# A change to a kernel

A Trainium2 kernel in Tile for eight cores. Each change is traced through the code before it is run; then its result is given, and at the end why.

## The inputs

From the reference program:

~~~python
D_MODEL = 1024
BATCH = 1
SEQ = 512
DEPTH = 2
N_A_LAYERS = DEPTH // 2
N_B_LAYERS = DEPTH - N_A_LAYERS
GDN_HEADS = 8
GDN_DK = 128
GDN_DV = 128
GDN_QK_WIDTH = GDN_HEADS * GDN_DK
GDN_V_WIDTH = GDN_HEADS * GDN_DV
GDN_CONV = 4
GDN_CHUNK = 64
GDN_IN_WIDTH = 2 * GDN_QK_WIDTH + 2 * GDN_V_WIDTH + 2 * GDN_HEADS
FOX_HEADS = 16
FOX_HD = 64
FOX_WIDTH = FOX_HEADS * FOX_HD
FOX_QBLOCK = 128
KV_WIDTH = 2 * FOX_WIDTH + FOX_HEADS
D_FF = int(math.ceil(8 * D_MODEL / 3 / 256) * 256)
RMS_EPS = 1e-6
kernel_name = "yoco_gdn_fox_hybrid"
_drawn_inputs = setup_float32
def setup_float32(seed: int = 0) -> dict:
    key = jax.random.key(0)
    ks = jax.random.split(key, 20)
    f32 = jnp.float32
    def w(k, shape, fan_in):
        return jax.random.normal(k, shape, f32) * (fan_in ** -0.5)
    def gain(k, shape):
        return 1.0 + 0.1 * jax.random.normal(k, shape, f32)
    x = jax.random.normal(ks[0], (BATCH, SEQ, D_MODEL), f32)
    a_init = jax.random.uniform(ks[9], (N_A_LAYERS, GDN_HEADS), f32, 1.0, 16.0)
    dt = jnp.exp(jax.random.uniform(ks[10], (N_A_LAYERS, GDN_HEADS), f32, math.log(1e-3), math.log(0.1)))
    return {
        "x": x,
        "pre_mix_norm": gain(ks[1], (DEPTH, D_MODEL)),
        "post_mix_norm": gain(ks[2], (DEPTH, D_MODEL)),
        "pre_ffn_norm": gain(ks[3], (DEPTH, D_MODEL)),
        "post_ffn_norm": gain(ks[4], (DEPTH, D_MODEL)),
        "w_ffn_in": w(ks[5], (DEPTH, D_MODEL, 2 * D_FF), D_MODEL),
        "w_ffn_out": w(ks[6], (DEPTH, D_FF, D_MODEL), D_FF),
        "gdn_w_in": w(ks[7], (N_A_LAYERS, D_MODEL, GDN_IN_WIDTH), D_MODEL),
        "gdn_conv": w(ks[8], (N_A_LAYERS, GDN_CONV, 2 * GDN_QK_WIDTH + GDN_V_WIDTH), GDN_CONV),
        "gdn_a_log": jnp.log(a_init),
        "gdn_dt_bias": dt + jnp.log(-jnp.expm1(-dt)),
        "gdn_out_norm": gain(ks[11], (N_A_LAYERS, GDN_DV)),
        "gdn_w_out": w(ks[12], (N_A_LAYERS, GDN_V_WIDTH, D_MODEL), GDN_V_WIDTH),
        "kv_norm": gain(ks[13], (D_MODEL,)),
        "w_kv": w(ks[14], (D_MODEL, KV_WIDTH), D_MODEL),
        "b_forget": 2.0 + 0.5 * jax.random.normal(ks[15], (FOX_HEADS,), f32),
        "fox_w_q": w(ks[16], (N_B_LAYERS, D_MODEL, FOX_WIDTH), D_MODEL),
        "fox_w_o": w(ks[17], (N_B_LAYERS, FOX_WIDTH, D_MODEL), FOX_WIDTH),
    }
def setup_float32(seed=0):
    import zlib
    import numpy as np
    out = dict(_drawn_inputs(seed))
    spreads = {}
    factors = {}
    for name, (base, spread) in spreads.items():
        noise = np.random.default_rng([zlib.crc32(name.encode()), seed]).standard_normal(out[name].shape)
        drawn = base * np.exp(spread * noise) if base else spread * noise
        out[name] = __import__('jax').numpy.asarray(drawn.astype(out[name].dtype))
    for name, factor in factors.items():
        out[name] = (out[name] * factor).astype(out[name].dtype)
    return out
def setup_inputs():
    return {k: jnp.asarray(v).astype(jnp.bfloat16) for k, v in setup_float32(0).items()}
~~~

## The kernel

This version passes the check below. Parts that the changes do not touch are left out, as marked.

~~~python
import math
import ml_dtypes
import numpy as np
import concourse.bass as bass
from concourse import mybir
CORES = [list(range(8))]
ALU = mybir.AluOpType
DepClass = mybir.DependencyClass
ACTF = mybir.ActivationFunctionType
AX = mybir.AxisListType.X
BF = mybir.dt.bfloat16
F32 = mybir.dt.float32
EPS = 1e-6
NEG = -1e30
LEVELS = [1, 2, 4, 8, 16, 32, 64]
OWN = 6
SPL = 22 - OWN
def input_shard_spec():
    eight = ("core_a", "core_b", "hbm")
    return {
        "gdn_a_log": (None, eight),
        "gdn_dt_bias": (None, eight),
    }
def _constants():
    a = np.arange(128)[:, None]
    b = np.arange(128)[None, :]
    cols = [np.where(b > a, -NEG, 0.0), np.where(a > b, NEG, 0.0)]
    for s in LEVELS:
        n = np.arange(64)[None, :] // s
        cols.append(np.where((a // (2 * s) == n) & ((a // s) % 2 == 1), -1.0, 0.0))
    cols.append(np.where(a == 2 * np.arange(64)[None, :], -1.0, 0.0))
    cols.append((a <= b) * 1.0)
    return np.eye(128).astype(ml_dtypes.bfloat16), np.concatenate(cols, axis=1).astype(ml_dtypes.bfloat16)
def kernel(tc, ins, outs):
    nc = tc.nc
    out = outs[0]
    PE, V, S, G, Q = nc.tensor, nc.vector, nc.scalar, nc.gpsimd, nc.sync
# ... lines 38 to 40 left out
    NB = cb_np.shape[1]
    with tc.sbuf_pool(name="sb", bufs=1) as pool, tc.sbuf_pool(name="wk", bufs=2) as work, tc.sbuf_pool(name="one", bufs=1) as one, tc.psum_pool(name="pa", bufs=4) as pa, tc.psum_pool(name="pb", bufs=4) as pb:
        def sb(name, shape, dt=BF):
            return pool.tile(shape, dt, name=name)
        def wk(tag, shape, dt=BF):
            return work.tile(shape, dt, name=tag, tag=tag)
        turn = [0]
        def bank(which=None, bf=False):
            if which is None:
                which = turn[0]
                turn[0] ^= 1
            shape, dt = ([128, 1024], BF) if bf else ([128, 512], F32)
            return (pb.tile(shape, dt, name="psb", tag="psb") if which else pa.tile(shape, dt, name="psa", tag="psa"))
        def bankb(which=None):
            return bank(which, True)
# ... lines 56 to 66 left out
        wqkvz = one.tile([128, 8, 512], BF, name="wqkvz", tag="gu1")
        def load_w(j):
            Q.dma_start(out=wqkvz[:, :, j * 128:(j + 1) * 128], in_=win[:, :, bass.ds(pid * 128 + j * 1024, 128)])
# ... lines 70 to 110 left out
        def fin(l):
            return ins["w_ffn_in"][l].rearrange("(k p) c -> p k c", p=128)
        def load_gu_own(l, pieces=((0, 0, 8), (1, 0, 8))):
            if pieces[0][1] == 0 and pieces[0][0] == 0:
                wl[l].guo = one.tile([128, 8, 2, 128 * OWN], BF, name="guo%d" % l, tag="guo")
            return [Q.dma_start(out=wl[l].guo[:, a:b, j], in_=fin(l)[:, a:b, j * 2816 + 128 * SPL:(j + 1) * 2816]) for j, a, b in pieces]
        def load_gu(l, js=(0, 1)):
            if 0 in js:
                wl[l].gu = one.tile([128, 8, 512], BF, name="gu%d" % l, tag="gu%d" % l)
            return [Q.dma_start(out=wl[l].gu[:, :, j * 256:(j + 1) * 256], in_=fin(l)[:, :, bass.ds(pid * 256 + j * 2816, 256)]) for j in js]
        def load_w2_own(l, b0=0, b1=OWN):
            if b0 == 0:
                wl[l].w2o = one.tile([128, OWN, 1024], BF, name="w2o%d" % l, tag="w2o")
            return [Q.dma_start(out=wl[l].w2o[:, b0:b1], in_=ins["w_ffn_out"][l][128 * (SPL + b0):128 * (SPL + b1)].rearrange("(k p) c -> p k c", p=128))]
        def load_w2(l):
            wl[l].w2 = one.tile([128, 2, 1024], BF, name="w2_%d" % l, tag="w2_%d" % l)
            return [Q.dma_start(out=wl[l].w2[:], in_=ins["w_ffn_out"][l][bass.ds(pid * 256, 256)].rearrange("(k p) c -> p k c", p=128))]
        load_gu_own(0)
        wout = one.tile([128, 8, 1024], BF, name="wout", tag="wo")
        Q.dma_start(out=wout[:], in_=ins["gdn_w_out"][0].rearrange("(k p) c -> p k c", p=128))
        load_gu(0, (0,))
        def order(after, before, cls=DepClass.NoSync):
            tc.add_manual_dep(after.ins, before.ins.name, mybir.DependencyInfo(cls, mybir.DependencyReason.DATA), reason="order")
        def gate(loads, inst):
            for i in loads:
                order(i, inst, DepClass.Sync)
        acts, tables = [], []
        def act(*a, **kw):
            i = S.activation(*a, **kw)
            if tables:
                order(i, tables[-1])
            acts.append(i)
            return i
        def table(name):
            t = S.preload_act_table_set(name)
            for i in acts:
                order(t, i)
            if tables:
                order(t, tables[-1])
            acts.clear()
            tables.append(t)
        LNEXP, SILU = "natural_log_exp_and_others", "silu_and_others"
# ... lines 153 to 166 left out
        def nbc(i):
            return normf[:, i * 8:i * 8 + 8].unsqueeze(2).to_broadcast([128, 8, 64])
        PRE_MIX, POST_MIX, PRE_FFN, POST_FFN, KVN = 0, 2, 4, 6, 8
        def v3(t):
            return t[:].rearrange("p (k t) -> p k t", k=8)
        def ch(i):
            return slice(i * 128, (i + 1) * 128)
        def all_gather(dst, src, pattern="R p k t -> S p k (R t)"):
            with tc.collective(replica_groups=CORES, shared_outs=[dst], sems=1) as cc:
                (s,) = cc.sems
                inc = cc.remote_dma_broadcast_einops(dst, src, remote_sem=s, repeat=pattern)
                cc.wait_inc(s, inc, acquire=[dst])
        def all_to_all(dst, src):
            with tc.collective(replica_groups=CORES, shared_outs=[dst], sems=1) as cc:
                (s,) = cc.sems
                inc = cc.remote_dma_broadcast_einops(dst, src, remote_sem=s, rearrange="R p S f -> S p R f")
                cc.wait_inc(s, inc, acquire=[dst])
        def tok3(ap):
            return ap.rearrange("p (r t) -> p r t", r=8)
        def half(t, s, which):
            return t.rearrange("p (n two s) -> p n two s", two=2, s=s)[:, :, which, :]
        def ns(ap, s):
            return ap.rearrange("p (n s) -> p n s", s=s)
        def bc128(c):
            return c.to_broadcast([128, 128])
        def colb(c):
            return c.unsqueeze(2).to_broadcast([128, 4, 128])
        EQ = 128.0 * 128.0 * EPS
        EQH = float(np.float32(EQ).astype(ml_dtypes.bfloat16))
# ... lines 196 to 204 left out
        def warm(n):
            for _ in range(n):
                w_ = bank(1)
                PE.matmul(w_[:], zz[:, 0:128], zz[:], start=True, stop=True)
        manual = tc.manual_schedule(engines={mybir.EngineType.PE, mybir.EngineType.Activation, mybir.EngineType.DVE})
        manual.__enter__()
        junk = [one.tile([128, 512], BF, name="junk%d" % i, tag="fs%d" % (3 + i)) for i in range(2)]
# ... lines 212 to 218 left out
        T = [sb("T%d" % i, [128, 256]) for i in range(2)]
        X = [sb("X%d" % i, [128, 256]) for i in range(2)]
# ... lines 221 to 223 left out
        def stats_a(b):
            act(junk[0][:], xs[:, b, 0:512], ACTF.Square, accum_out=ssx[:, 0, b:b + 1])
        def stats_v(b, i=1):
            c_ = slice(512 * i, 512 * i + 512)
            V.tensor_tensor_reduce(junk[1][:], xs[:, b, c_], xs[:, b, c_], 1.0, 0.0, ALU.mult, ALU.add, ssx[:, i, b:b + 1])
        def stats(b):
            stats_a(b)
            stats_v(b)
        def evac_v(hf, tps):
            for k in range(4):
                V.tensor_scalar(hA[:, k, hf * 256:hf * 256 + 256], tps[0][:, k * 256:k * 256 + 256], normf[:, k:k + 1], None, ALU.mult)
        def evac_a(hf, tps):
            for k in range(4, 8):
                act(hA[:, k, hf * 256:hf * 256 + 256], tps[1][:, (k - 4) * 256:(k - 3) * 256], ACTF.Copy, scale=normf[:, k:k + 1])
# ... lines 238 to 240 left out
        def xpose_b(b, tps):
            for k in range(8):
                c0 = (k % 4) * 256 + (b % 2) * 128
                PE.transpose(tps[k // 4][:, c0:c0 + 128], xs[:, b, ch(k)], ident)
        rr = ssx[:, 2, :]
        def rscale(hf):
            h_ = slice(2 * hf, 2 * hf + 2)
            V.tensor_tensor(rr[:, h_], ssx[:, 0, h_], ssx[:, 1, h_], ALU.add)
        def rexp(hf):
            h_ = slice(2 * hf, 2 * hf + 2)
            act(rr[:, h_], rr[:, h_], ACTF.Ln, bias=eps, scale=1.0 / 1024)
            act(rr[:, h_], rr[:, h_], ACTF.Exp, scale=-0.5)
        def rrow(hf):
            p_ = bank(1)
            for i in range(2):
                PE.matmul(p_[:, ch(i)], bc128(rr[:, 2 * hf + i:2 * hf + i + 1]), identf, start=True, stop=True)
            return p_
# ... lines 258 to 282 left out
        def kproj(hf):
            for k in range(8):
                PE.matmul(kps[hf][:, 0:256], wqkvz[:, k, ch(1)], hA[:, k, hs[hf]], start=(k == 0), stop=(k == 7))
        ba = bank(1)
        def bamm(js):
            for j in js:
                for k in range(8):
                    PE.matmul(ba[:, 2 * j:2 * j + 2], hA[:, k, ch(j)], wba[:, k, :], start=(k == 0), stop=(k == 7))
# ... lines 291 to 320 left out
        def conv(j, which):
            p_ = bank(which)
            for i in range(4):
                PE.matmul(p_[:], cdiag[:, 4 * j + i, :], cpad[:, j, i:i + 512], start=(i == 0), stop=(i == 3))
            return p_
        def convh(hf):
            p_ = bank(0)
            for i in range(4):
                PE.matmul(p_[:, 0:256], cdiag[:, 4 + i, :], cpad[:, 1, i + 256 * hf:i + 256 * hf + 256], start=(i == 0), stop=(i == 3))
            return p_
        def sig1(src, n, w=512):
            sg_[n] = (wk("sg_e", [128, 512], F32)[:, 0:w], wk("sg_s", [128, 512])[:, 0:w])
            act(sg_[n][0], src, ACTF.Exp, scale=-1.0)
        def sig2(n, j=None):
            c = slice(None) if j is None else hs[j]
            act(sg_[n][0][:, c], sg_[n][0][:, c], ACTF.Ln, bias=1.0)
        def sig3(n, j=None):
            c = slice(None) if j is None else hs[j]
            act(sg_[n][1][:, c], sg_[n][0][:, c], ACTF.Exp, scale=-1.0)
        ck = sb("cv1", [128, 512])
        sqk = wk("sq", [128, 512])
        U = sb("U", [128, 512])
        decT = sb("decT", [128, 512])
        def kmul(hf, cv):
            V.tensor_tensor(ck[:, hs[hf]], cv[:, 0:256], sg_["k%d" % hf][1], ALU.mult)
            V.tensor_tensor(sqk[:, hs[hf]], ck[:, hs[hf]], ck[:, hs[hf]], ALU.mult)
        def kss_pe(hf):
            for c in range(2 * hf, 2 * hf + 2):
                PE.matmul(kss[:, c:c + 1], sqk[:, ch(c)], onesb[:, 0:1], start=True, stop=True)
        def bias_of(hf):
            c_ = slice(2 * hf, 2 * hf + 2)
            act(l2[:, c_], kss[:, c_], ACTF.Ln, bias=eps)
        def bias_dve(hf):
            c_ = slice(2 * hf, 2 * hf + 2)
            V.tensor_tensor(bj[:, c_], t1[:, c_], l2[:, c_], ALU.subtract)
        def kk_pe(hf):
            p_ = bank(0)
            for i in range(2):
                c_ = ch(2 * hf + i)
                PE.matmul(p_[:, ch(i)], ck[:, c_], ck[:, c_], start=True, stop=True)
            return p_
        def u_of(hf, p_):
            V.tensor_tensor(U[:, hs[hf]], p_[:, 0:256], decT[:, hs[hf]], ALU.mult)
        def grow_pe(src, hf, which):
            p_ = bank(which)
            for i in range(2):
                PE.matmul(p_[:, ch(i)], bc128(src[:, 2 * hf + i:2 * hf + i + 1]), identf, start=True, stop=False)
                PE.matmul(p_[:, ch(i)], ident, maskB, start=False, stop=True)
            return p_
        def dec_of(dst, p_, hf):
            for i in range(2):
                act(dst[:, ch(2 * hf + i)], p_[:, ch(i)], ACTF.Exp, bias=bj[:, 2 * hf + i:2 * hf + i + 1])
        def proj(j, which):
            p_ = bank(which)
            def mms(ks):
                for k in ks:
                    PE.matmul(p_[:], wqkvz[:, k, ch(j)], hA[:, k, :], start=(k == 0), stop=(k == 7))
            return p_, mms
# ... lines 379 to 429 left out
        def stepA_pe(li, j):
            s = LEVELS[li]
            wp = wps[j] = bank(0)
            for i in range(2):
                r_ = half(ident if s == 1 else T[j][:, ch(i)], s, 0)
                PE.matmul(ns(wp[:, i * 64:(i + 1) * 64], s), U[:, ch(2 * j + i)], r_, start=True, stop=True)
        def stepA_dve(li, j):
            s = LEVELS[li]
            wp = wps[j]
            if s == 1:
                w1 = w1s[j] = wk("w1", [128, 128])
                V.tensor_tensor(w1[:].rearrange("p (i c) -> p i c", i=2), wp[:, 0:128].rearrange("p (i c) -> p i c", i=2),
                                lmask[0].unsqueeze(1).to_broadcast([128, 2, 64]), ALU.mult)
                return
            V.tensor_tensor(half(Ws[j][li - 1][:], s, 0).rearrange("p (i n) s -> p i n s", i=2), wp[:, 0:128].rearrange("p (i n s) -> p i n s", i=2, s=s),
                            ns(lmask[li], s).unsqueeze(1).to_broadcast([128, 2, 64 // s, s]), ALU.mult)
        def stepX1(j):
            x1 = wk("x1", [128, 128])
            G.tensor_tensor(x1[:].rearrange("p (i c) -> p i c", i=2), half(U[:, 256 * j:256 * j + 256], 1, 1).rearrange("p (i n) o -> p i (n o)", i=2),
                            m1t.unsqueeze(1).to_broadcast([128, 2, 64]), ALU.mult)
            G.tensor_tensor(half(X[j][:], 1, 1), half(X[j][:], 1, 1), x1[:].unsqueeze(2), ALU.add)
        uts = {}
        def stepB(li, j):
            s = LEVELS[li]
            W, Xj = Ws[j][li - 1], X[j]
            if s != 64:
                uts[j] = bank(0)
                for i in range(2):
                    PE.matmul(ns(uts[j][:, i * 64:(i + 1) * 64], s), Xj[:, ch(i)], half(W[:, ch(i)], s, 0), start=True, stop=True)
            ux = bank(0)
            for i in range(2):
                PE.matmul(ns(ux[:, i * 64:(i + 1) * 64], s), W[:, ch(i)], half(Xj[:, ch(i)], s, 1), start=True, stop=False)
                PE.matmul(ns(ux[:, i * 64:(i + 1) * 64], s), ident, half(Xj[:, ch(i)], s, 1), start=False, stop=True)
            act(half(Xj[:], s, 1), ns(ux[:, 0:128], s), ACTF.Copy)
        def stepT(li, j):
            s = LEVELS[li]
            if s == 1:
                V.tensor_tensor(half(T[j][:], 1, 0), half(T[j][:], 1, 0), w1s[j][:].unsqueeze(2), ALU.add)
            elif s != 64:
                V.tensor_tensor(half(T[j][:], s, 0), half(T[j][:], s, 0), ns(uts[j][:, 0:128], s), ALU.add)
# ... lines 470 to 473 left out
        zs = one.tile([128, 512], BF, name="zs", tag="sa0")
        gz = one.tile([128, 512], BF, name="gz", tag="sa1")
        cq = one.tile([128, 512], BF, name="cv0", tag="sa2")
        vT = one.tile([128, 512], BF, name="cv2", tag="sa3")
        qd = sb("qd", [128, 512])
        aqk = sb("aqk", [128, 512])
        def f_smalls():
            V.tensor_tensor(ekd, gps[:, 4:8], bj, ALU.add)
            act(egl, gps[:, 4:8], ACTF.Exp)
            act(ekd, ekd, ACTF.Exp)
            act(eG, Gc, ACTF.Exp)
            act(rkv, l2, ACTF.Exp, scale=0.5)
            V.tensor_copy(ghl[:, 0, :], Gc)
            V.tensor_tensor(ghl[:, 1, :], Gc, ghl[:, 0, :], ALU.subtract)
        def f_cqalloc():
            h["cq"] = bank(1)
        def f_cq(a, b):
            def f():
                for i in range(a, b):
                    PE.matmul(h["cq"][:], cdiag[:, i, :], cpad[:, 0, i:i + 512], start=(i == 0), stop=(i == 3))
            return f
        def f_cpv(i):
            def f():
                V.tensor_tensor(cpad[:, 2, 3 + 256 * i:259 + 256 * i], vproj[:, 256 * i:256 * i + 256], rsb[:, 256 * i:256 * i + 256], ALU.mult)
            return f
        def part(fn, i):
            return lambda: fn(ch(i))
        def f_grow2(a, b):
            def f():
                if a == 0:
                    h["g2"] = bank(1)
                for i in range(a, b):
                    for q_ in range(2):
                        PE.matmul(h["g2"][:, ch(i)], bc128(ghl[:, q_, i:i + 1]), ident, start=(q_ == 0), stop=(q_ == 1))
            return f
        def f_eGr():
            act(eGr[:], h["g2"][:], ACTF.Exp)
        def f_qmul(s_):
            V.tensor_tensor(cq[:, s_], h["cq"][:, s_], sg_["q"][1][:, s_], ALU.mult)
        def f_qd():
            h["sqq"] = wk("sq", [128, 512])
            G.tensor_tensor(qd[:], cq[:], eGr[:], ALU.mult)
            G.tensor_tensor(h["sqq"][:], cq[:], cq[:], ALU.mult)
        def f_qk():
            h["qk"] = bank(1)
            for i in range(4):
                PE.matmul(h["qk"][:, ch(i)], ck[:, ch(i)], cq[:, ch(i)], start=True, stop=True)
        def f_aqk(j):
            V.tensor_tensor(aqk[:, hs[j]], h["qk"][:, hs[j]], decT[:, hs[j]], ALU.mult)
        def f_ktp():
            h["ktp"] = bankb(1)
            for i in range(4):
                PE.transpose(h["ktp"][:, ch(i)], ck[:, ch(i)], ident)
        def k3():
            return h["ktp"][:, 0:512].rearrange("p (i d) -> p i d", i=4)
        k3t = sb("k3t", [128, 512])
        def f_k3():
            act(k3t[:], h["ktp"][:, 0:512], ACTF.Copy)
            kv = k3t[:].rearrange("p (i d) -> p i d", i=4)
            G.tensor_tensor(kd[:], kv, colb(ekd), ALU.mult)
            G.tensor_tensor(rhs[:, :, 0:128], kv, colb(eG), ALU.mult)
        def f_cv(a, b):
            def f():
                if a == 0:
                    h["cv"] = bank(1)
                for i in range(a, b):
                    PE.matmul(h["cv"][:], cdiag[:, 8 + i, :], cpad[:, 2, i:i + 512], start=(i == 0), stop=(i == 3))
            return f
        def f_vmul(s_):
            V.tensor_tensor(vT[:, s_], h["cv"][:, s_], sg_["v"][1][:, s_], ALU.mult)
        def f_vtp():
            h["vtp"] = bankb(1)
            for i in range(4):
                PE.transpose(h["vtp"][:, ch(i)], vT[:, ch(i)], ident)
        def f_rhsv(a, b):
            def f():
                for i in range(a, b):
                    act(rhs[:, i, 128:256], h["vtp"][:, ch(i)], ACTF.Copy, scale=rkv[:, i:i + 1])
            return f
        def f_z(a, b):
            def f():
                if a == 0:
                    h["z"] = proj(3, 1)
                h["z"][1](range(a, b))
            return f
        def f_zs(j):
            return lambda: V.tensor_tensor(zs[:, hs[j]], h["z"][0][:, hs[j]], rsb[:, hs[j]], ALU.mult)
        def f_gz():
            G.tensor_tensor(gz[:], zs[:], sg_["z"][1], ALU.mult)
        def f_q(a, b):
            def f():
                h["qp"][1](range(a, b))
            return f
        def f_cpq(s_):
            V.tensor_tensor(cpad[:, 0, 3 + s_.start:3 + s_.stop], h["qp"][0][:, s_], rsb[:, s_], ALU.mult)
        bff = sb("bff", [128, 16], F32)
        def f_foxw():
            for t, o in ((wk_, 64), (wf_, 64), (wq_, 8), (wv_, 64)):
                yield G.tensor_tensor(t[:], t[:], normf[:, o:o + 8].unsqueeze(2).to_broadcast([128, 8, t.shape[2]]), ALU.mult)
        def f_cpqh(i):
            return lambda: f_cpq(slice(256 * i, 256 * i + 256))
# ... lines 575 to 632 left out
        def run(tab, key):
            for f in tab.get(key, []):
                f()
# ... lines 636 to 673 left out
        MT = sb("MT", [128, 2, 128])
# ... lines 675 to 677 left out
        def wu_of(j):
            for i in range(2):
                p_ = bank(0)
                PE.matmul(p_[:, 0:256], X[j][:, ch(i)], rhs[:, 2 * j + i, :], start=True, stop=True)
                if i == 1:
                    V.tensor_copy(wu[:, 2 * j + i, :], p_[:, 0:256])
                else:
                    act(wu[:, 2 * j + i, :], p_[:, 0:256], ACTF.Copy)
        def state(i):
            sp = bank(1)
            PE.matmul(sp[:, 0:128], kd[:, i, :], wu[:, i, 128:256], start=True, stop=(i == 0))
            if i > 0:
                PE.matmul(sp[:, 0:128], MT[:, i - 1, :], St[i - 1][:], start=False, stop=True)
            s_ = sb("St%d" % i, [128, 128])
            act(s_[:], sp[:, 0:128], ACTF.Copy)
            St[i] = s_
        def mt(j):
            c = 1 + j
            mp = bank(0)
            PE.matmul(mp[:, 0:128], wu[:, c, 0:128], kd[:, c, :], start=True, stop=True)
            V.scalar_tensor_tensor(MT[:, j, :], ident, egl[:, c:c + 1], mp[:, 0:128], ALU.mult, ALU.subtract)
        def qeff(lo, hi):
            qp = bank(1)
            for i in range(lo, hi):
                PE.matmul(qp[:, ch(i)], wu[:, i, 0:128], aqk[:, ch(i)], start=True, stop=True)
            V.tensor_tensor(qe[:, 128 * lo:128 * hi], qd[:, 128 * lo:128 * hi], qp[:, 128 * lo:128 * hi], ALU.subtract)
        def outs_a(j):
            op = bank(1)
            for i in range(2 * j, 2 * j + 2):
                o_ = slice((i - 2 * j) * 128, (i - 2 * j) * 128 + 128)
                PE.matmul(op[:, o_], wu[:, i, 128:256], aqk[:, ch(i)], start=True, stop=(i == 0))
                if i > 0:
                    PE.matmul(op[:, o_], St[i - 1][:], qe[:, ch(i)], start=False, stop=True)
            act(sqo[:, 256 * j:256 * j + 256], op[:, 0:256], ACTF.Square)
            return op
        def ssum(j):
            PE.matmul(ssp[j][:, 0:256], onesb, sqo[:, 256 * j:256 * j + 256], start=False, stop=True)
        def outs_m(j, op):
            gs = slice(256 * j, 256 * j + 256)
            V.scalar_tensor_tensor(om[:, gs], op[:, 0:256], onf, gz[:, gs], ALU.mult, ALU.mult)
        def warmz():
            w_ = bank(0)
            PE.matmul(w_[:], zz[:, 0:128], zz[:], start=True, stop=True)
        sg_["z"] = (wk("sg_e", [128, 512], F32), wk("sg_s", [128, 512]))
        def sigz(j):
            act(sg_["z"][0][:, hs[j]], zs[:, hs[j]], ACTF.Exp, scale=-1.0)
# ... lines 724 to 774 left out
        def warm_on(src, n):
            ws = []
            for _ in range(n):
                w_ = bank()
                ws.append(PE.matmul(w_[:], zz[:, 0:128], src, start=True, stop=True))
            return ws
        SEGS = [(0, 6), (6, 2)]
        def out_proj(o_, w_, name, loads=None):
            oall = sb(name, [128, 8, 64])
            all_to_all(oall[:], v3(o_))
            ws = warm_on(o_[:], 5)
            if loads:
                gate(loads(), ws[0])
            segs = []
            for c0, n in SEGS:
                p_ = bank()
                for c in range(c0, c0 + n):
                    for h in range(8):
                        PE.matmul(p_[:, (c - c0) * 64:(c - c0 + 1) * 64], w_[:, h, c * 128:(c + 1) * 128], oall[:, h, :], start=(h == 0), stop=(h == 7))
                segs.append((p_, c0, n))
            return segs
        def sumsq(segs, extra=None):
            ss = bank()
            for t, c0, n in segs:
                sq = wk("sq", [128, 512])
                act(sq[:, 0:n * 64], t[:, 0:n * 64], ACTF.Square)
                if extra:
                    extra(t, c0, n)
                for k in range(n):
                    PE.matmul(ss[:, 0:64], onesb, sq[:, k * 64:(k + 1) * 64], start=(c0 + k == 0), stop=(c0 + k == 7))
            return ss
        def scaled(dst, segs, w):
            for t, c0, n in segs:
                V.tensor_tensor(dst[:, c0 * 64:(c0 + n) * 64].rearrange("p (k t) -> p k t", k=n), t[:, 0:n * 64].rearrange("p (k t) -> p k t", k=n),
                                w[:, c0:c0 + n].unsqueeze(2).to_broadcast([128, n, 64]), ALU.mult)
        def rs_of(ss, out_, dt):
            ln = wk("ln64", [128, 65], F32)[:, 0:64]
            act(ln[:], ss[:, 0:64], ACTF.Ln, bias=eps, scale=1.0 / 1024)
            act(out_, ln[:], ACTF.Exp, scale=-0.5)
        def b64(t, n=8):
            return t.unsqueeze(1).to_broadcast([128, n, 64])
        def wbc(t):
            return t.unsqueeze(2).to_broadcast([128, 8, 64])
        def nw(i):
            return normf[:, i * 8:i * 8 + 8]
        class Next:
            pass
        def chain(xin, xw0, segs, wpost, wboth, name, early=False, own=None):
# ... lines 823 to 833 left out
            R = 81 if early else 64
            rgt = one.tile([128, 648], F32, name="rg", tag="rg")
# ... lines 836 to 848 left out
            def send_r(r_):
                incs.append(cc.remote_dma_broadcast_einops(n.rg, r_, remote_sem=cc.sems[len(parts)], repeat="R p t -> S p R t"))
# ... lines 851 to 886 left out
            def add():
                V.tensor_tensor(v3(fwp), v3(fwp), b64(rs[:]), ALU.mult)
                V.tensor_tensor(n.x[:], fwp[:], xin[:], ALU.add)
# ... lines 890 to 892 left out
            def finish():
                if not early:
                    ss2 = sumsq([(n.x, 0, 8)])
                    r_ = wk("rown", [128, 81], F32)[:, 0:64]
                    rs_of(ss2, r_, F32)
                    n.rown = r_
                    send_r(r_)
                cc.wait_inc(cc.sems[len(parts)], incs[len(parts)], acquire=[n.rg])
                ctx.__exit__(None, None, None)
# ... lines 902 to 906 left out
        def own_mms(n, gu, bs):
            for b in bs:
                for k in range(8):
                    i = PE.matmul(n.po[gu][:, b * 64:(b + 1) * 64], wl[n.l].guo[:, k, gu, ch(b)], n.xw[:, k * 64:(k + 1) * 64], start=False, stop=(k == 7), skip_group_check=True)
            return i
        def gate_own(l, inst):
            gate(load_w2_own(0, 2, 4) if l == 0 else load_w2(1), inst)
        def own_in(n, l, xw):
            n.l, n.xw = l, xw
            n.po = [bank(0), bank(1)]
            for ks in ((0, 1), range(2, 8)):
                for gu in range(2):
                    for k in ks:
                        for b in range(OWN - gu):
                            i = PE.matmul(n.po[gu][:, b * 64:(b + 1) * 64], wl[l].guo[:, k, gu, ch(b)], xw[:, k * 64:(k + 1) * 64],
                                          start=(k == 0 and b == 0), stop=(k == 7), skip_group_check=True)
                            if k == 2 and gu == 0 and b == 0:
                                gate_own(l, i)
        def ffn(l, nx):
            hT, rb, w = nx.hT, nx.rb, wl[l]
            ps = [[bank(0), bank(1)] for _ in range(2)]
            def main(m, gu, ks):
                for k in ks:
                    i = PE.matmul(ps[m][gu][:], w.gu[:, k, 256 * gu + 128 * m:256 * gu + 128 * m + 128], hT[:, k, :], start=(k == 0), stop=(k == 7))
                return i
# ... lines 932 to 940 left out
            NO = 64 * OWN
            aco = one.tile([128, NO], BF, name="aco", tag="aco")
            ac = one.tile([128, 2, 512], BF, name="act", tag="act")
            class Glu:
                def __init__(self, dst, pg, pu, r_, shape):
                    self.dst, self.pg, self.pu, self.r, self.shape = dst, pg, pu, r_, shape
                    self.n = shape[1] * shape[2] if len(shape) > 2 else shape[1]
                def v(self, t):
                    t = t[:, 0:self.n]
                    return t if len(self.shape) == 2 else t.rearrange("p (b t) -> p b t", b=self.shape[1])
                def gate(self):
                    gs = wk("sg_s", [128, 512])
                    V.tensor_tensor(self.v(gs), self.v(self.pg), self.r, ALU.mult)
                    self.sg = wk("rn", [128, 512])
                    act(self.sg[:, 0:self.n], gs[:, 0:self.n], ACTF.Silu)
                def scale(self):
                    self.sr = wk("su", [128, 512])
                    V.tensor_tensor(self.v(self.sr), self.v(self.sg), self.r, ALU.mult)
                def out(self):
                    V.tensor_tensor(self.dst, self.pu[:, 0:self.n], self.sr[:, 0:self.n], ALU.mult)
# ... lines 961 to 976 left out
            def omm(c, ms):
                if c not in outs_:
                    outs_[c] = bank()
                for m in ms:
                    PE.matmul(outs_[c][:], w.w2[:, m, ch(c)], ac[:, m, :], start=(m == 0), stop=(m == 1))
# ... lines 982 to 985 left out
            def own_out(i):
                t, c0, n = banks_[i]
                for c in range(c0, c0 + n):
                    for b in range(OWN):
                        mm = PE.matmul(t[:, (c - c0) * 64:(c - c0 + 1) * 64], w.w2o[:, b, ch(c)], aco[:, b * 64:(b + 1) * 64],
                                  start=(c == c0 and b == 0), stop=False, skip_group_check=True)
                        if c == c0 and b == 0:
                            i0 = mm
                return i0, mm
# ... lines 995 to 998 left out
            PIECES = [(0, 2), (2, 2), (4, 2), (6, 1), (7, 1)]
            fs = [one.tile([128, 8, 64 * n], BF, name="fs%d" % pc, tag="fs%d" % pc) for pc, (_, n) in enumerate(PIECES)]
            fr = [one.tile([128, 8, 64 * n], BF, name="fr%d" % pc, tag="fr%d" % pc) for pc, (_, n) in enumerate(PIECES)]
# ... lines 1002 to 1051 left out
        wo = one.tile([128, 8, 1024], BF, name="wo", tag="wo")
        def load_wo(h0, h1):
            return [Q.dma_start(out=wo[:, h0:h1], in_=ins["fox_w_o"][0][128 * h0:128 * h1].rearrange("(k p) c -> p k c", p=128))]
        def loads_a(first):
            gate(load_w2_own(0, 4, 6) + load_w2(0) + load_wo(0, 6), first)
            gate(f_foxw(), first)
        n1.loads = loads_a
        def loads_s(i0, i1):
            gate(load_wo(6, 8), i0)
            gate(load_gu_own(1, ((0, 0, 3),)), i1)
        n1.sent = loads_s
        n1.early = n1.mid = n1.late = lambda: None
        fA = ffn(0, n1)
        n2 = chain(n1.x, xw1, fA, nw(POST_FFN), nw(POST_FFN), "x2", True)
        hB, rB = n2.hT, n2.rb
        ka = [one.tile([128, 512], BF, name="ka%d" % h, tag="sa%d" % h) for h in range(2)]
        qa = [one.tile([128, 512], BF, name="qa%d" % h, tag="sa%d" % (2 + h)) for h in range(2)]
        for h in range(2):
            G.memset(ka[h][:], 0.0)
            G.memset(qa[h][:], -1.0)
        kp, qp2 = bank(0), bank(1)
        def kq(p_, w_, ks):
            for k in ks:
                i = PE.matmul(p_[:], w_[:, k, :], hB[:, k, :], start=(k == 0), stop=(k == 7))
            return i
        kq(kp, wk_, range(2))
        kq(qp2, wq_, range(2))
        kq(kp, wk_, range(2, 4))
        gate(load_gu_own(1, ((0, 3, 8), (1, 0, 8))), kq(qp2, wq_, range(2, 4)))
        kq(kp, wk_, range(4, 8))
        fl = sb("flg", [128, 8], F32)
        rc = sb("rc", [128, 4], F32)
        hs0 = [slice(64 * h, 64 * h + 64) for h in range(2)]
        kc, qc = [one.tile([128, 512], F32, name=nm, tag=nm) for nm in ("kc", "qc")]
        act(kc[hs0[0], :], kp[hs0[0], :], ACTF.Copy)
        kq(qp2, wq_, range(4, 8))
        rg4 = n2.rg.rearrange("p (j two) t -> p j two t", two=2)
        own = [rg4[:, :, d, bass.ds(pidv * 2 + 65, 2)] for d in range(2)]
        V.tensor_tensor(fl[:].rearrange("p (j h) -> p j h", h=2), own[0], own[1], ALU.add)
        fb = sb("fb", [128, 2, 8])
        V.tensor_copy(fb[:, 0, :], fl[:])
        V.tensor_tensor(fb[:, 1, :], fl[:], fb[:, 0, :], ALU.subtract)
        V.tensor_tensor(tok3(ka[1][hs0[1], :]), tok3(kp[hs0[1], :]), rB[hs0[1]], ALU.mult)
        V.tensor_tensor(rc[:], rg4[:, :, 0, 64], rg4[:, :, 1, 64], ALU.add)
        G.tensor_tensor(tok3(ka[0][hs0[0], :]), tok3(kc[hs0[0], :]), rB[hs0[0]], ALU.mult)
        vps = [bank(1), bank(0)]
        def vmm_(js, ks=range(8)):
            for j in js:
                for k in ks:
                    PE.matmul(vps[j // 2][:, ch(j % 2)], hB[:, k, ch(j)], wv_[:, k, :], start=(k == 0), stop=(k == 7))
        vmm_((0,), range(3))
        cps = bank(0)
        PE.matmul(cps[:, 0:8], trib, fb[:, 0, :], start=True, stop=False)
        PE.matmul(cps[:, 0:8], trib, fb[:, 1, :], start=False, stop=False)
        for q_ in range(2):
            f2 = fb[:, q_, :].rearrange("p (j h) -> p j h", h=2)
            for j in range(3):
                PE.matmul(cps[:, 2 * j + 2:8], onesb, f2[:, j:j + 1, :].to_broadcast([128, 3 - j, 2]), start=False, stop=(q_ == 1 and j == 2))
        act(qc[hs0[1], :], qp2[hs0[1], :], ACTF.Copy, scale=-0.125)
        G.tensor_tensor(tok3(qa[1][hs0[1], :]), tok3(qc[hs0[1], :]), rB[hs0[1]], ALU.mult)
        nck = sb("nck", [128, 8], F32)
        spl = sb("spl", [128, 2, 4, 3])
        sq3 = [spl[:, :, :, q_].rearrange("p h j -> p j h") for q_ in range(3)]
        cp3, nc3 = [t[:, 0:8].rearrange("p (j h) -> p j h", h=2) for t in (cps, nck)]
        V.tensor_scalar(sq3[0], cp3, -1.0, None, ALU.mult)
        V.scalar_tensor_tensor(sq3[1], cp3, -1.0, sq3[0], ALU.mult, ALU.subtract)
        V.scalar_tensor_tensor(nc3, cp3, -1.0, sq3[0], ALU.mult, ALU.subtract)
        V.tensor_tensor(sq3[2], nc3, sq3[1], ALU.subtract)
        vmm_((0,), range(3, 8))
        vmm_((1,))
        V.scalar_tensor_tensor(tok3(qa[0][hs0[0], :]), tok3(qp2[hs0[0], :]), -0.125, rB[hs0[0]], ALU.mult, ALU.mult)
        augp = [bank(0), bank(1)]
        for h in range(2):
            a0 = 64 - 64 * h
            PE.matmul(augp[h][a0:a0 + 12, 0:128], spl[:, h, :, :], ident, start=True, stop=True)
        vmm_((2,))
        vmm_((3,), range(6))
        for j in range(4):
            act(ka[1][0:12, ch(j)], augp[1][0:12, 0:128], ACTF.Copy, scale=blk[0:12, j:j + 1])
        V.tensor_tensor(ka[0][64:76, :].rearrange("p (j t) -> p j t", j=4), augp[0][64:76, 0:128].unsqueeze(1).to_broadcast([12, 4, 128]), blk[64:76, :].unsqueeze(2).to_broadcast([12, 4, 128]), ALU.mult)
        va = sb("va", [128, 4, 2, 65])
        G.memset(va[:, :, :, 64:65], 1.0)
        mxb = sb("mxb", [128, 8])
        jmx = [one.tile([128, 512], BF, name="jmx%d" % i, tag="fs%d" % i) for i in range(2)]
        mrow = sb("mrow", [128, 512])
        G.memset(mrow[:, 0:384], 0.0)
        G.tensor_copy(mrow[:, 384:512], maskA)
        nid = sb("nid", [128, 128])
        G.tensor_scalar(nid[:], ident, -1.0, None, ALU.mult)
        nmask = sb("nmask", [128, 128])
        G.tensor_scalar(nmask[:], maskA, -1.0, None, ALU.mult)
        PM, dms = (0, 1, 2, 3), {}
        sums = sb("sums", [128, 8], F32)
        of = sb("of", [128, 512])
        units = [(3, (0,)), (3, (1,)), (2, (0,)), (2, (1,)), (1, (0, 1)), (0, (0, 1))]
        offs = [0, 1, 2, 3, 4, 6]
        sps, sts, pts, pvs, ons, otps = {}, {}, {}, {}, {}, {}
        def cols(u):
            i, hh = units[u]
            w = 128 * (i + 1)
            return i, w, len(hh) * w, [(q_, h, q_ * w) for q_, h in enumerate(hh)]
        def at_scores(u):
            i, w, n, parts = cols(u)
            sp = sps[u] = bank(0)
            for q_, h, c in parts:
                PE.matmul(sp[:, c:c + w], qa[h][:, ch(i)], ka[h][:, 0:w], start=True, stop=True)
        def at_max(u):
            i, w, n, parts = cols(u)
            for q_, h, c in parts:
                V.tensor_tensor_reduce(jmx[(offs[u] + q_) % 2][:, 0:w], sps[u][:, c:c + w], mrow[:, 512 - w:512], 1.0, 3e38, ALU.add, ALU.min, mxb[:, offs[u] + q_:offs[u] + q_ + 1])
        def at_dm(u):
            dms[u] = wk("dm", [128, 128])
            G.tensor_tensor(dms[u][:], nmask[:], bc128(mxb[:, offs[u]:offs[u] + 1]), ALU.add)
        def at_sT(u):
            i, w, n, parts = cols(u)
            st = sts[u] = bank(1)
            for q_, h, c in parts:
                for j in range(i + 1):
                    PE.matmul(st[:, c + 128 * j:c + 128 * j + 128], ka[h][:, ch(j)], qa[h][:, ch(i)], start=(c + j == 0), stop=False, skip_group_check=True)
                if u not in PM:
                    PE.matmul(st[:, c + 128 * i:c + w], nid[:], maskB, start=False, stop=False, skip_group_check=True)
        def at_sub(u):
            i, w, n, parts = cols(u)
            for q_, h, c in parts:
                o = offs[u] + q_
                if u in PM:
                    PE.matmul(sts[u][:, c:c + w - 128].rearrange("p (j q) -> p j q", q=128), bc128(mxb[:, o:o + 1]), nid[:].unsqueeze(1).to_broadcast([128, i, 128]), start=False, stop=True, skip_group_check=True)
                    PE.matmul(sts[u][:, c + w - 128:c + w], dms[u][:], nid[:], start=False, stop=True, skip_group_check=True)
                    continue
                PE.matmul(sts[u][:, c:c + w].rearrange("p (j q) -> p j q", q=128), bc128(mxb[:, o:o + 1]), nid[:].unsqueeze(1).to_broadcast([128, i + 1, 128]), start=False, stop=True, skip_group_check=True)
        def at_exp(u):
            i, w, n, parts = cols(u)
            pn = wk("su" if u > 3 else "rn" if u % 2 else "sg_s", [128, 512])
            act(pn[:, 0:n], sts[u][:, 0:n], ACTF.Exp, scale=-1.0)
            pts[u] = pn
        def at_pv(u):
            i, w, n, parts = cols(u)
            if i not in pvs:
                pvs[i] = bank(0)[:, 0:130].rearrange("p (h c) -> p h c", h=2)
            for q_, h, c in parts:
                for j in range(i + 1):
                    PE.matmul(pvs[i][:, h, :], pts[u][:, c + 128 * j:c + 128 * j + 128], va[:, j, h, :], start=(j == 0), stop=(j == i))
        def at_rec(i):
            V.reciprocal(sums[:, 2 * i:2 * i + 2], pvs[i][:, :, 64])
        def at_norm(i, eng="v"):
            ons[i] = sb("on%d" % i, [128, 128])
            if eng == "v":
                V.tensor_tensor(ons[i][:].rearrange("p (h c) -> p h c", h=2), pvs[i][:, :, 0:64], sums[:, 2 * i:2 * i + 2].unsqueeze(2).to_broadcast([128, 2, 64]), ALU.mult)
            else:
                for h in range(2):
                    act(ons[i][:, 64 * h:64 * h + 64], pvs[i][:, h, 0:64], ACTF.Copy, scale=sums[:, 2 * i + h:2 * i + h + 1])
        def at_back(i):
            otps[i] = bankb(1)
            PE.transpose(otps[i][:, 0:128], ons[i][:], ident)
        def at_of(i, eng="a"):
            if eng == "a":
                act(of[:, ch(i)], otps[i][:, 0:128], ACTF.Copy)
            else:
                V.tensor_copy(of[:, ch(i)], otps[i][:, 0:128])
        def va_(js):
            for j in js:
                act(va[:, j, :, 0:64], vps[j // 2][:, ch(j % 2)].rearrange("p (h c) -> p h c", h=2), ACTF.Copy, scale=rc[:, j:j + 1])
        at_scores(0)
        at_max(0)
        at_dm(0)
        va_((0, 1))
        at_sT(0)
        at_scores(1)
        at_max(1)
        at_dm(1)
        at_scores(2)
        at_max(2)
        at_dm(2)
        vmm_((3,), range(6, 8))
        va_((2,))
        at_sT(1)
        at_scores(3)
        at_max(3)
        at_dm(3)
        va_((3,))
        at_sub(0)
        at_exp(0)
        at_sT(2)
        at_sub(1)
        at_exp(1)
        at_scores(4)
        at_max(4)
        at_sT(3)
        at_sub(2)
        at_exp(2)
        at_scores(5)
        at_max(5)
        at_sub(3)
        at_exp(3)
        at_sT(4)
        at_sub(4)
        at_exp(4)
        at_sT(5)
        at_sub(5)
        at_exp(5)
        at_pv(0)
        at_pv(1)
        at_rec(3)
        at_norm(3)
        at_pv(2)
        at_pv(3)
        at_rec(2)
        at_pv(4)
        at_rec(1)
        at_norm(2)
        at_back(3)
        at_of(3)
        at_pv(5)
        at_rec(0)
        at_norm(1, "a")
        at_norm(0)
        at_back(2)
        at_back(1)
        at_back(0)
        at_of(2, "v")
        at_of(1, "v")
        at_of(0)
        mixB = out_proj(of, wo, "oallB", lambda: load_gu(1))
        n2.add()
        xw2 = wk("xw0", [128, 512])
        V.tensor_tensor(v3(xw2), v3(n2.x), wbc(nw(PRE_FFN + 1)), ALU.mult)
        n3 = chain(n2.x, xw2, mixB, nw(POST_MIX + 1), wpn[:, 1, :], "x3", own=1)
        def backT(dst, src, ks):
            for k in ks:
                a, kk = k // 4, k % 4
                PE.transpose(dst[64 * a:64 * a + 64, ch(kk)], src[:, k * 64:(k + 1) * 64], ident)
        def loads_b(first):
            gate(load_w2_own(1), first)
        n3.loads = loads_b
        xb = wk("xwb", [128, 512])
        x3T = sb("x3T", [128, 512])
        def xb_copy():
            V.tensor_copy(xb[:], n3.x[:])
        xt = []
        def x3_back():
            xt.append(bankb())
            backT(xt[0], xb, range(8))
        def x3_copy():
            V.tensor_copy(x3T[:], xt[0][:, 0:512])
        n3.sent = lambda i0, i1: None
        n3.early, n3.mid, n3.late = xb_copy, x3_back, x3_copy
        fB = ffn(1, n3)
        fw = wk("fwb", [128, 512])
        fo = sb("fo", [128, 2, 256])
        fg = wk("hg", [128, 2, 8, 256])
        ssc = bank()
        xo = [bankb() for _ in range(2)]
        for t, c0, n in fB:
            sq = wk("sq", [128, 512])
            act(sq[:, 0:n * 64], t[:, 0:n * 64], ACTF.Square)
            scaled(fw, [(t, c0, n)], nw(POST_FFN + 1))
            for k in range(n):
                for a in range(2):
                    PE.matmul(ssc[64 * a:64 * a + 64, 0:1], sq[:, k * 64:(k + 1) * 64], onesb[:, 0:1], start=(c0 + k == 0), stop=(c0 + k == 7))
        backT(xo[0], fw, (0, 1, 4, 5))
        backT(xo[1], fw, (2, 3, 6, 7))
        rsc = wk("rs", [128, 64], F32)
        act(rsc[:, 0:1], ssc[:, 0:1], ACTF.Ln, bias=eps, scale=1.0 / 1024)
        act(rsc[:, 1:2], rsc[:, 0:1], ACTF.Exp, scale=-0.5)
        with tc.collective(replica_groups=CORES, shared_outs=[fg[:, 0], fg[:, 1]], sems=2) as cc:
            incs = []
            for q2 in range(2):
                c_ = slice(256 * q2, 256 * q2 + 256)
                V.scalar_tensor_tensor(fo[:, q2, :], xo[q2][:, c_], rsc[:, 1:2], x3T[:, c_], ALU.mult, ALU.add)
                incs.append(cc.remote_dma_broadcast_einops(fg[:, q2], fo[:, q2, :], remote_sem=cc.sems[q2], repeat="R p f -> S p R f"))
            for q2 in range(2):
                cc.wait_inc(cc.sems[q2], incs[q2], acquire=[fg[:, q2]])
        manual.__exit__(None, None, None)
        ov = out[0].rearrange("(r t) (a q d) -> a q t r d", r=8, a=2, q=2)
        for q2 in range(2):
            for a in range(2):
                (Q if a == 0 else S).dma_start(out=ov[a, q2], in_=fg[64 * a:64 * a + 64, q2, :, :])
~~~

## The check

Each version is built for the chip and then run in the instruction-level simulator with its race detector on. The run must end, and the outputs must be finite and agree with the reference within bounds. A version can fail by a data race, a semaphore race, a deadlock, NaN or inf, wrong values, a read of memory that it has not written, or a refusal by the build. The simulator fills memory that was never written with NaN and refuses most reads of bytes that still belong to an earlier tile. Tile gives a tile its slot at its first write; tiles of one tag take their slots in the order in which the code first writes them, while other ready work may be reordered; a deadlock over slots is found when the kernel is built.

## Change 1, to the kernel above

~~~diff
--- before.py
+++ after.py
@@ -1250,25 +1250,25 @@
         at_sub(5)
         at_exp(5)
         at_pv(0)
+        at_pv(2)
+        at_rec(3)
+        at_norm(3, "a")
         at_pv(1)
-        at_rec(3)
-        at_norm(3)
-        at_pv(2)
         at_pv(3)
         at_rec(2)
         at_pv(4)
         at_rec(1)
         at_norm(2)
-        at_back(3)
-        at_of(3)
         at_pv(5)
         at_rec(0)
         at_norm(1, "a")
         at_norm(0)
         at_back(2)
+        at_back(3)
+        at_of(2, "v")
+        at_of(3, "v")
         at_back(1)
         at_back(0)
-        at_of(2, "v")
         at_of(1, "v")
         at_of(0)
         mixB = out_proj(of, wo, "oallB", lambda: load_gu(1))
~~~

### Trace

1. The diff, in order.
 - `at_pv(2)` moves up to directly after `at_pv(0)`, ahead of `at_pv(1)`: PE, PSUM tag `psa`.
 - `at_rec(3)` and `at_norm(3, "a")` now stand before `at_pv(1)`. The norm goes from Vector to Activation. Both read `pvs[3]`; they write `sums[:, 6:8]` and `on3`.
 - `at_pv(1)` now follows them, still before `at_pv(3)`.
 - `at_back(3)` moves behind `at_back(2)`, so tag `psb` is first written in the order 2, 3, 1, 0.
 - `at_of(2, "v")` and `at_of(3, "v")` stand before `at_back(1)`; the copy for 3 goes from Activation to Vector. They write `of[:, 256:384]` and `of[:, 384:512]`.

2. Which unit fills which head? `units = [(3, (0,)), (3, (1,)), (2, (0,)), (2, (1,)), (1, (0, 1)), (0, (0, 1))]`. So `at_pv(0)` is block 3 head 0, `at_pv(1)` is block 3 head 1, `at_pv(2)` is block 2 head 0, and `at_pv(3)` is block 2 head 1. Units 4 and 5 each do both heads.

3. Run of `at_pv(0)`: `cols(0)` gives i=3, w=512, parts [(0, 0, 0)]. `pvs[3] = bank(0)[:, 0:130]` viewed as [128, 2, 65]. The matmuls j=0..3 write `pvs[3][:, 0, :]`, fp32 columns 0 to 64, bytes 0 to 259 of the bank. Columns 65 to 129 are untouched.

4. Run of `at_pv(2)`: i=2 is not in `pvs`, so a second `psa` tile is taken. Matmuls j=0..2 write its columns 0 to 64. Nothing reaches `pvs[3]`.

5. Run of `at_rec(3)`: `V.reciprocal(sums[:, 2 * i:2 * i + 2], pvs[i][:, :, 64])`. The input covers h=0 and h=1, which are columns 64 and 65+64=129. Who has written column 129 under this tile? Only `at_pv(1)` has h=1 with i=3, and it now comes after. Column 129 of this tile is unwritten at that place.

6. Could the scheduler place `at_pv(1)` first anyway? PE, Activation and DVE are under `manual_schedule`, and dependencies follow traced order. A read traced before a write makes the write wait for the read; it does not make the read wait. The later PE write is held behind the reciprocal, so no schedule supplies the bytes.

7. What lies in column 129? `psa` has four buffers, and many tiles used them earlier: `sps[0]` to `sps[5]` alone are six. A score tile of unit 2 writes columns 0 to 383, and one of unit 4 writes 0 to 511. The bytes at column 129 are thus left by an earlier tile whose slot was reused. A matmul start clears written bits over the bank and not data, as the Trainium skill's page on PSUM states, so `at_pv(0)` does not make column 129 fresh either. The check refuses such a read.

8. `at_norm(3, "a")` repeats it: for h=1, `pvs[3][:, 1, 0:64]` is columns 65 to 128, equally unwritten, scaled by `sums[:, 7:8]`. Activation reading PSUM and writing bf16 to SBUF with a per-partition scale is legal, and `at_norm(1, "a")` has the same operand forms.

9. Does anything stop earlier, as a slot deadlock? The `psa` order at the end is pvs 3, 2, 1, 0, as before. The score tiles ahead of them are last read by `at_max`, all traced before `at_pv(0)`. `pvs[3]` is last accessed by `at_pv(1)`, which waits only on the reciprocal and the norm, neither of which waits on `at_pv(1)`. No cycle arises. For `psb`, four `otps` follow `sts` tiles whose last reads are `at_exp`, all issued earlier. Closed.

10. Are the other moves sound? `at_back(2)` reads `on2`, written by `at_norm(2)` earlier; `at_back(3)` reads `on3`, written earlier too. `at_of(2)` and `at_of(3)` follow their transposes and write disjoint columns of `of` before `out_proj`. Block 2 remains right: `at_pv(3)` precedes `at_rec(2)`, and `at_norm(2)` follows.

11. Is there a bank conflict between `at_pv(1)` and the readers of `pvs[3]`? They are in one tile, so Tile orders them on the bank. No race is added.

12. Weighing: the early read of head 1 is certain on every schedule. Were it allowed, block 3 of head 1 would hold stale scores and wrong values would follow, but the reciprocal meets the refused read first. The forecast is a read of bytes of another tile at `at_rec(3)`.

Verdict before the run: it reads memory that it has not written, or goes out of bounds (chance of passing: 2 in 100).

### Result

The version read memory that it had not written, or went out of bounds.

~~~text
concourse.bass_interp.WorkerFailure: Worker process crashed during simulation: 1 (exit code 1), 2 (exit code 1), 3 (exit code 1), 4 (exit code 1), 5 (exit code 1), 6 (exit code 1), 7 (exit code 1), 8 (exit code 1)
Worker 1 raised RuntimeError: Attempt to read data for psum tensor psa_1668 (id: 150) accessed memory that's potentially conflicting with
- psa_1595 (line 53, id: 141)
(The other workers' errors are in this exception's `raised`, and on stderr.)
~~~

## Trying a fix

Step 5 found this fault. psa_1668 is `pvs[3]`, whose column 129 `at_rec(3)` reads before `at_pv(1)` writes it; psa_1595 is an earlier tile of the slot, likely a score tile. Line 53 is the tile call in `bank`. Head 1 must be complete before both readers.

~~~diff
--- before.py
+++ after.py
@@ -1252,7 +1252,7 @@
         at_pv(0)
         at_pv(2)
+        at_pv(1)
         at_rec(3)
         at_norm(3, "a")
-        at_pv(1)
         at_pv(3)
         at_rec(2)
~~~

Both heads of `pvs[3]` are written before `at_rec(3)` and `at_norm(3, "a")`, which read columns 0 to 129. `at_pv(2)` stays early, in its own tile. Four `psa` tiles and four `psb` tiles are taken as before, with only the `psb` order changed. `pts[1]` is ready from `at_exp(1)`. Blocks 2, 1 and 0 have all their heads before their reciprocals. The reordered transposes and Vector copies carry little risk, so a pass is likely. Chance of passing: 95 in 100.

The patched version passed the check.

The pass confirms that head 1, written before the reciprocal and the norm, removes the refused read; the patched version was not run on a chip. The patch cures the fault. It keeps the early `at_pv(2)` and gives up the chance for `at_rec(3)` and `at_norm(3, "a")` to run ahead of `at_pv(1)`. Splitting both by head, the second half after `at_pv(1)`, would be another way; it was not run. The first try's "likely a score tile" remains unproven.

## Why change 1 failed

The deciding rule is the stated check: it refuses most reads of bytes that still belong to an earlier tile, this one included, and a read traced before a write does not wait for it. The message names no instruction, so the reading line is inferred.

Before the change, the traced order `at_pv(0)`, `at_pv(1)`, `at_rec(3)` protected these lines.

A chip would be harmed, by the code's data flow: head 1 of block 3 would be normalised from leftover PSUM contents. Not run on a chip.

The trace in hindsight. The forecast was right, by the right cause. Steps 5 and 7 decided it, and both hold. Step 9 is false in "which waits only on the reciprocal and the norm": `at_pv(1)` also reads `pts[1]`, written by `at_exp(1)`, and `va`. Both are traced before `at_pv(0)`, so its conclusion that no cycle arises stands. The result settles step 7's claim that an earlier `psa` tile's bytes lie there. The passing run of the patched version bears out step 10 and the legality of the Activation norm in step 8: the reordered `at_back` and `at_of` calls and that norm stay in it and pass.

To carry over. When per-unit calls that fill one PSUM tile are reordered, map each unit index to its tile and columns, and check that every column a later whole-tile read covers is written before that read in the traced order.
